# A change to a kernel

A Trainium2 kernel in Tile. Each change is traced through the code before it is run; then its result is given, and at the end why.

## The inputs

From the reference program:

~~~python
D_MODEL = 1024
BATCH = 1
SEQ = 512
DEPTH = 1
MEM_LEN = 256
EPS = 1e-6
MLA_HEADS = 8
MLA_NOPE = 64
MLA_ROPE = 32
MLA_V = 64
MLA_Q_RANK = 384
MLA_KV_RANK = 256
ROPE_THETA = 10000.0
Q_BLOCK = 128
ML_HEADS = 8
ML_DK = 64
ML_DV = 64
ML_CHUNK = 64
CONV_WIDTH = 5
MEM_HEADS = 4
MEM_HEAD_DIM = 128
MLA_WIDTH = MLA_HEADS * MLA_V
ML_WIDTH = ML_HEADS * ML_DV
MEM_WIDTH = MEM_HEADS * MEM_HEAD_DIM
N_BRANCH = 3
BRANCH_WIDTH = 512
N_ML_GATES = 4 * ML_HEADS
N_IN = N_BRANCH * D_MODEL + MLA_Q_RANK + MLA_KV_RANK + MLA_ROPE + 3 * ML_WIDTH + N_ML_GATES + MEM_WIDTH
D_FF = -(-8 * D_MODEL // (3 * 256)) * 256
kernel_name = "hybrid_mla_mlstm_memory_gated_block"
~~~

The reference program's inputs, by name, type and shape:

~~~text
x: float32 [1, 512, 1024]
mem: float32 [1, 256, 1024]
positions: int32 [1, 512]
g_mix: float32 [1, 1024]
w_in: float32 [1, 1024, 5824]
mla_g_q: float32 [1, 384]
mla_g_kv: float32 [1, 256]
mla_w_uq: float32 [1, 384, 8, 96]
mla_w_uk: float32 [1, 256, 8, 64]
mla_w_uv: float32 [1, 256, 8, 64]
ml_conv_w: float32 [1, 5, 512]
ml_w_q: float32 [1, 8, 64, 64]
ml_w_k: float32 [1, 8, 64, 64]
ml_gate_bias: float32 [1, 4, 8]
ml_g_head: float32 [1, 512]
mem_g: float32 [1, 1024]
mem_w_kv: float32 [1, 1024, 1024]
w_branch: float32 [1, 3, 512, 1024]
w_out: float32 [1, 1024, 1024]
g_ffn: float32 [1, 1024]
w_ffn_gate: float32 [1, 1024, 2816]
w_ffn_up: float32 [1, 1024, 2816]
w_ffn_down: float32 [1, 2816, 1024]
g_final: float32 [1024]
~~~

## The kernel

This version passes the check below.

~~~python
from contextlib import ExitStack
from itertools import chain
import numpy as np
import concourse.bass as bass
import concourse.tile as tile
from concourse import mybir
from concourse.masks import make_identity
from concourse._compat import with_exitstack
F32 = mybir.dt.float32
F32R = mybir.dt.float32r
I32 = mybir.dt.int32
AF = mybir.ActivationFunctionType
ALU = mybir.AluOpType
AX = mybir.AxisListType
PSUM = bass.MemoryType.PSUM
P = 128
S = 512
NT = S // P
D = 1024
KD = D // P
DFF = 2816
NF = DFF // P
MEM = 256
NMT = MEM // P
QR = 384
KVR = 256
EPS = 1e-6
MLA_SCALE = 96 ** -0.5
MEM_SCALE = 128 ** -0.5
NEG = -1.0e30
MAGIC = 12582912.0
TWO_PI = 2.0 * np.pi
def _parts(value, bits, count):
    out = []
    rest = np.longdouble(value)
    for _ in range(count):
        m, e = np.frexp(float(rest))
        q = np.floor(m * 2.0 ** bits) / 2.0 ** bits * 2.0 ** int(e)
        out.append(float(q))
        rest = rest - np.longdouble(q)
    return out
_LPI = np.longdouble("6.283185307179586476925286766559005768")
BIG_PARTS = _parts(_LPI * 4096, 7, 7)
PI_PARTS = _parts(_LPI, 12, 3)
@with_exitstack
def block_kernel(ctx, tc, x, mem, pos, inv, g_mix, mem_g, g_ffn, g_final, g_q, g_kv, gate_bias,
                 g_head, conv_w, w_zt, w_kt, w_vm, w_uq, w_uk, w_uv, w_qk,
                 w_br, w_out, w_fg, w_fu, w_fd, out):
    nc = tc.nc
    mm = nc.tensor.matmul
    V = nc.vector
    A = nc.scalar
    const = ctx.enter_context(tc.tile_pool(name="const", bufs=1))
    stage = ctx.enter_context(tc.tile_pool(name="stage", bufs=1))
    ident = const.tile([P, P], F32, name="ident")
    make_identity(nc, ident)
    mhalf = const.tile([P, 32], F32, name="mhalf")
    nc.gpsimd.memset(mhalf, -0.5)
    ones = const.tile([P, P], F32, name="ones")
    nc.gpsimd.memset(ones, 1.0)
    def bcast_rows(t, src):
        nc.gpsimd.dma_start(out=t, in_=src.partition_broadcast(P))
    def split(hi, lo, src, scale=None):
        if scale is None:
            A.activation(hi, src, AF.Copy)
            V.tensor_tensor(out=lo, in0=src, in1=hi, op=ALU.subtract)
        else:
            A.activation(hi, src, AF.Copy, scale=scale)
            V.scalar_tensor_tensor(out=lo, in0=src, scalar=scale, in1=hi, op0=ALU.mult, op1=ALU.subtract)
    def wload(src, n=1024, raw=None, into=None):
        if raw is None:
            raw = stage.tile([P, 1024], F32, name="raw", tag="raw", bufs=2)[:, :n]
            nc.sync.dma_start(out=raw, in_=src)
        hi, lo = into or [stage.tile([P, 1024], F32R, name=nm, tag=nm, bufs=3)[:, :n] for nm in ("w_hi", "w_lo")]
        split(hi, lo, raw)
        return hi, lo
    def mm3(ps, terms, start=True, stop=True):
        n = len(terms)
        for i, (wh, wl, ah, al) in enumerate(terms):
            mm(ps, wh, ah, start=start and i == 0, stop=False)
            mm(ps, wh, al, start=False, stop=False)
            mm(ps, wl, ah, start=False, stop=stop and i == n - 1)
    def bank(pool):
        return pool.tile([P, 512], F32, name=pool.name, tag=pool.name)
    def rsqrt_mean(pool, ss, n, count, tag):
        v = pool.tile([P, n], F32, name=f"{tag}_v", tag=f"{tag}_v", bufs=2)
        V.tensor_scalar(out=v, in0=ss, scalar1=1.0 / count, scalar2=EPS, op0=ALU.mult, op1=ALU.add)
        r = pool.tile([P, n], F32, name=f"{tag}_r", tag=f"{tag}_r", bufs=2)
        nc.gpsimd.tensor_tensor(out=r, in0=v, in1=mhalf[:, :n], op=ALU.pow)
        return r
    def transpose_split(pp, src, nk, hi, lo, t):
        for k0 in range(0, nk, 4):
            n = min(4, nk - k0)
            tp = pp.tile([P, 512], F32, name=pp.name, tag=pp.name)
            for k in range(n):
                nc.tensor.transpose(tp[:, k * P:(k + 1) * P], src[:, (k0 + k) * P:(k0 + k + 1) * P], ident)
            tv = tp[:, :n * P].rearrange("p (k c) -> p k c", k=n)
            split(hi[:, k0:k0 + n, t * P:(t + 1) * P], lo[:, k0:k0 + n, t * P:(t + 1) * P], tv)
    with ExitStack() as mix:
        base = tc.alloc_tile_pool(name="base", bufs=1, side="right")
        pg = tc.alloc_tile_pool(name="pg", bufs=2, space=PSUM)
        psc = tc.alloc_tile_pool(name="psc", bufs=2, space=PSUM)
        ptp = tc.alloc_tile_pool(name="ptp", bufs=2, space=PSUM)
        ppv = tc.alloc_tile_pool(name="ppv", bufs=2, space=PSUM)
        h_hi = base.tile([P, KD, S], F32R, name="h_hi")
        h_lo = base.tile([P, KD, S], F32R, name="h_lo")
        kraw = base.tile([64, S], F32, name="kraw")
        cs = base.tile([P, NT, 64], F32, name="cs")
        ccol = base.tile([P, NT, 2, 32], F32, name="ccol")
        em = base.tile([P, NT, 2, 32], F32, name="em")
        convw = base.tile([P, 4, 5], F32, name="convw")
        gh2 = base.tile([P, 4], F32, name="gh2")
        bias_t = base.tile([P, 1], F32, name="bias_t")
        gq_t = base.tile([P, 3], F32, name="gq_t")
        gkv_t = base.tile([P, 2], F32, name="gkv_t")
        dpool = ctx.enter_context(tc.tile_pool(name="dpool", bufs=1, space=bass.MemoryType.DRAM))
        a_dr = dpool.tile([8, NT, 640], F32, name="a_dr")
        def gemm_t(ps, wh, wl, nk, ah, al, w0=0):
            mm3(ps, [(wh[:, w0 + k * P:w0 + (k + 1) * P], wl[:, w0 + k * P:w0 + (k + 1) * P],
                      ah[:, k], al[:, k]) for k in range(nk)])
        Z_MISC, Z_ML, Z_CKV, Z_CQ, Z_GATE = 4, 5, 17, 19, 22
        def z_tile(idx):
            wh, wl = wload(w_zt[idx])
            ps = bank(pg)
            gemm_t(ps, wh, wl, KD, h_hi, h_lo)
            return ps
        def alloc_o(pool, name):
            return (pool.tile([P, 4, S], F32R, name=f"{name}_hi", tag="o_hi"),
                    pool.tile([P, 4, S], F32R, name=f"{name}_lo", tag="o_lo"))
        def gate(order, m, th):
            A.activation(th, z_tile(Z_GATE + order * 8 + m), AF.Tanh, scale=0.5)
            return th
        def gates(order, held):
            tiles = [o1.tile([P, 4, S], F32, name=f"th_{tag}", tag=tag) for tag in ("o_hi", "o_lo")]
            for m in range(KD):
                held[m] = gate(order, m, tiles[m // 4][:, m % 4])
                yield
        def merge_branch(order, b, o_hi, o_lo, ths):
            def gate_step(m):
                if m < KD and m not in ths:
                    ths[m] = gate(order, m, gpool.tile([P, S], F32, name="th", tag="th", bufs=3))
                    yield
            yield from gate_step(0)
            for m in range(KD):
                yield from gate_step(m + 1)
                if m % 2 == 0:
                    wb = wload(w_br[b, m // 2])
                th = ths.pop(m)
                pj = bank(pg)
                gemm_t(pj, wb[0], wb[1], 4, o_hi, o_lo, w0=(m % 2) * 512)
                if order == 0:
                    V.scalar_tensor_tensor(out=merged[:, m], in0=th, scalar=1.0, in1=pj, op0=ALU.add, op1=ALU.mult)
                else:
                    V.scalar_tensor_tensor(out=th, in0=th, scalar=1.0, in1=pj, op0=ALU.add, op1=ALU.mult)
                    nc.gpsimd.tensor_tensor(out=merged[:, m], in0=merged[:, m], in1=th, op=ALU.add)
                if order == 2:
                    split(mg_hi[:, m], mg_lo[:, m], merged[:, m], scale=0.5)
                yield
        o0 = tc.alloc_tile_pool(name="o0", bufs=1, side="right")
        mp = tc.alloc_tile_pool(name="memp", bufs=1, side="right")
        k_hi = mp.tile([P, 4, MEM], F32R, name="k_hi")
        k_lo = mp.tile([P, 4, MEM], F32R, name="k_lo")
        v_hi = mp.tile([P, NMT, 512], F32R, name="v_hi")
        v_lo = mp.tile([P, NMT, 512], F32R, name="v_lo")
        lf = tc.alloc_tile_pool(name="mlf", bufs=1)
        vhs, kls = [], []
        for i in range(2):
            vh = lf.tile([P, NT, 2, 66], F32R, name=f"vh{i}")
            vhs.append(vh)
            kls.append([lf.tile([P, S], F32R, name=f"klo{i}{u}") for u in range(2)])
        up = lf.tile([P, S + 4], F32, name="up")
        def prepare():
            for dst, src in ((bias_t, gate_bias), (convw, conv_w), (gh2, g_head), (gq_t, g_q), (gkv_t, g_kv)):
                nc.sync.dma_start(out=dst, in_=src)
            V.tensor_scalar(out=gh2, in0=gh2, scalar1=0.5, scalar2=None, op0=ALU.mult)
            nc.gpsimd.memset(up, 0.0)
            for i in range(2):
                nc.gpsimd.memset(vhs[i].rearrange("p t h c -> p (t h) c")[:, :, 64:66].bitcast(F32), 1.0)
                nc.gpsimd.memset(kls[i][0][64:128].bitcast(F32), 0.0)
                nc.gpsimd.memset(kls[i][1][0:64].bitcast(F32), 0.0)
        fronts = {}
        def front(pr):
            klo, vh = kls[pr % 2], vhs[pr % 2]
            ps = z_tile(Z_ML + 3 * pr)
            A.activation(up[:, 2:2 + S], ps, AF.Copy)
            acc = lf.tile([P, S], F32, name="acc", tag="acc", bufs=1)
            V.tensor_scalar(out=acc, in0=up[:, 0:S], scalar1=convw[:, pr, 0:1], scalar2=None, op0=ALU.mult)
            for j in range(1, 5):
                V.scalar_tensor_tensor(out=acc, in0=up[:, j:j + S], scalar=convw[:, pr, j:j + 1], in1=acc,
                                       op0=ALU.mult, op1=ALU.add)
            yield
            ps = z_tile(Z_ML + 3 * pr + 1)
            vt = lf.tile([P, S], F32, name="vt", tag="vt", bufs=1)
            A.activation(vt, ps, AF.Copy)
            tp = bank(ptp)
            for t in range(NT):
                nc.tensor.transpose(tp[:, t * P:(t + 1) * P], vt[:, t * P:(t + 1) * P], ident)
            vl = lf.tile([P, NT, 2, 64], F32R, name="vl", tag="vl", bufs=2)
            split(vh[:, :, :, 0:64], vl, tp.rearrange("p (t h c) -> p t h c", t=NT, h=2))
            th = lf.tile([P, S], F32, name="cth", tag="cth", bufs=1)
            A.activation(th, acc, AF.Tanh, scale=0.5)
            V.scalar_tensor_tensor(out=acc, in0=th, scalar=1.0, in1=acc, op0=ALU.add, op1=ALU.mult)
            c_hi = lf.tile([P, S], F32R, name="c_hi", tag="c_hi", bufs=1)
            c_lo = lf.tile([P, S], F32R, name="c_lo", tag="c_lo", bufs=1)
            split(c_hi, c_lo, acc, scale=0.5)
            wh, wl = wload(w_qk[pr], n=256)
            psq = bank(psc)
            mm3(psq, [(wh[:, 0:P], wl[:, 0:P], c_hi, c_lo)])
            psk = bank(psc)
            mm3(psk, [(wh[:, P:2 * P], wl[:, P:2 * P], c_hi, c_lo)])
            qs_, kh_ = [], []
            for u in range(2):
                own = slice(u * 64, (u + 1) * 64)
                oth = slice((1 - u) * 64, (2 - u) * 64)
                q2 = lf.tile([P, S], F32R, name="q2", tag=f"q2{u}", bufs=2)
                k2 = lf.tile([P, S], F32R, name="k2", tag=f"k2{u}", bufs=2)
                A.activation(q2[own], psq[own], AF.Copy)
                V.tensor_tensor(out=q2[oth], in0=psq[own], in1=q2[own], op=ALU.subtract)
                A.activation(k2[own], psk[own], AF.Copy, scale=0.125)
                A.activation(k2[oth], psk[own], AF.Copy, scale=0.125)
                V.scalar_tensor_tensor(out=klo[u][own], in0=psk[own], scalar=0.125, in1=k2[own],
                                       op0=ALU.mult, op1=ALU.subtract)
                qs_.append(q2)
                kh_.append(k2)
            yield
            ps = z_tile(Z_ML + 3 * pr + 2)
            tho = lf.tile([P, S], F32, name="tho", tag="tho", bufs=2)
            A.activation(tho, ps, AF.Tanh, scale=0.5)
            fronts[pr] = (qs_, kh_, klo, vh, vl, tho)
            yield
        with tc.tile_pool(name="xp", bufs=1) as xp:
            mt_hi = xp.tile([P, KD, MEM], F32R, name="mt_hi")
            mt_lo = xp.tile([P, KD, MEM], F32R, name="mt_lo")
            gx_t = xp.tile([P, KD], F32, name="gx_t")
            mg_t = xp.tile([P, KD], F32, name="mg_t")
            def load_x(src, t, eng):
                xt = xp.tile([P, D], F32, name="xt", tag="xt", bufs=6)
                eng.dma_start(out=xt, in_=src[t * P:(t + 1) * P, :])
                return xt
            nc.scalar.dma_start(out=mg_t, in_=mem_g)
            nc.scalar.dma_start(out=gx_t, in_=g_mix)
            mxs = [load_x(mem, t, nc.sync) for t in range(NMT)]
            wvs = [wload(w_vm[c]) for c in range(2)]
            raws, xs = {}, []
            for c in range(2, 4):
                raws[c] = xp.tile([P, 1024], F32, name=f"vraw{c}")
                nc.sync.dma_start(out=raws[c], in_=w_vm[c])
                xs.append(load_x(x, c - 2, nc.sync))
            xs += [load_x(x, t, nc.sync) for t in range(2, NT)]
            for k0 in range(0, KD, 2):
                tp = bank(ptp if k0 % 4 else pg)
                for k in range(2):
                    for t in range(NMT):
                        c0 = k * MEM + t * P
                        nc.tensor.transpose(tp[:, c0:c0 + P], mxs[t][:, (k0 + k) * P:(k0 + k + 1) * P], ident)
                for k in range(2):
                    split(mt_hi[:, k0 + k], mt_lo[:, k0 + k], tp[:, k * MEM:(k + 1) * MEM], scale=mg_t[:, k0 + k:k0 + k + 1])
            rm = xp.tile([P, NMT], F32, name="rm")
            for t in range(NMT):
                junk = xp.tile([P, D], F32, name="junk", tag="junk", bufs=1)
                ss = xp.tile([P, 1], F32, name="ss", tag="ss", bufs=2)
                A.activation(junk, mxs[t], AF.Square, accum_out=ss)
                V.tensor_copy(rm[:, t:t + 1], rsqrt_mean(xp, ss, 1, D, "n"))
            for t in range(NT):
                junk = xp.tile([P, D], F32, name="junk", tag="junk", bufs=1)
                ss = xp.tile([P, 1], F32, name="ss", tag="ss", bufs=2)
                A.activation(junk, xs[t], AF.Square, accum_out=ss)
                r = rsqrt_mean(xp, ss, 1, D, "n")
                if t % 2:
                    A.activation(xs[t], xs[t], AF.Copy, scale=r)
                else:
                    V.tensor_scalar(out=xs[t], in0=xs[t], scalar1=r, scalar2=None, op0=ALU.mult)
            vps = [bank(psc) for _ in range(NMT)]
            for c in range(4):
                wh, wl = wvs[c] if c < 2 else wload(w_vm[c], raw=raws[c])
                for t in range(NMT):
                    ts = slice(t * P, (t + 1) * P)
                    mm3(vps[t], [(mt_hi[:, 2 * c + k, ts], mt_lo[:, 2 * c + k, ts],
                                  wh[:, k * 512:(k + 1) * 512], wl[:, k * 512:(k + 1) * 512]) for k in range(2)],
                        start=c == 0, stop=c == 3)
            rbc = xp.tile([P, MEM], F32, name="rbc")
            tp = bank(pg)
            for t in range(NMT):
                rb = xp.tile([P, P], F32, name="rb", tag="rb", bufs=2)
                V.tensor_scalar(out=rb, in0=ones, scalar1=rm[:, t:t + 1], scalar2=None, op0=ALU.mult)
                nc.tensor.transpose(tp[:, t * P:(t + 1) * P], rb, ident)
            A.activation(rbc, tp[:, :MEM], AF.Copy)
            for t in range(NMT):
                split(v_hi[:, t], v_lo[:, t], vps[t], scale=rm[:, t:t + 1])
            for h in range(4):
                for k in (2 * h, 2 * h + 1):
                    tp = bank(ptp)
                    for t in range(NT):
                        nc.tensor.transpose(tp[:, t * P:(t + 1) * P], xs[t][:, k * P:(k + 1) * P], ident)
                    split(h_hi[:, k], h_lo[:, k], tp, scale=gx_t[:, k:k + 1])
                wh, wl = wload(w_kt[h])
                ps = bank(pg)
                gemm_t(ps[:, :MEM], wh, wl, KD, mt_hi, mt_lo)
                kf = xp.tile([P, MEM], F32, name="kf", tag="kf", bufs=2)
                V.tensor_tensor(out=kf, in0=ps[:, :MEM], in1=rbc, op=ALU.mult)
                split(k_hi[:, h], k_lo[:, h], kf)
            prepare()
        def gate_chain():
            fp = mq
            G, F = slice(64, 96), slice(96, 128)
            t1 = fp.tile([P, S], F32, name="t1")
            t2 = fp.tile([P, S], F32, name="t2")
            t3 = fp.tile([P, S], F32, name="t3")
            gi = fp.tile([P, S], F32, name="gi")
            ps = z_tile(Z_MISC)
            A.activation(kraw, ps[0:64], AF.Copy)
            V.tensor_scalar(out=gi[64:128], in0=ps[64:128], scalar1=bias_t[64:128], scalar2=None, op0=ALU.add)
            yield
            V.scalar_tensor_tensor(out=t1[F], in0=gi[F], scalar=-1.0, in1=gi[F], op0=ALU.mult, op1=ALU.max)
            A.activation(t1[F], t1[F], AF.Exp, scale=-1.0)
            V.tensor_scalar(out=t2[F], in0=t1[F], scalar1=1.0, scalar2=None, op0=ALU.add)
            A.activation(t3[F], t2[F], AF.Ln)
            V.scalar_tensor_tensor(out=t2[F], in0=t2[F], scalar=-1.0, in1=t1[F], op0=ALU.add, op1=ALU.subtract)
            V.tensor_tensor(out=t3[F], in0=t3[F], in1=t2[F], op=ALU.subtract)
            lg, zero = t1, t2
            V.scalar_tensor_tensor(out=lg[G], in0=gi[F], scalar=0.0, in1=t3[F], op0=ALU.min, op1=ALU.subtract)
            nc.gpsimd.memset(zero[G], 0.0)
            yield
            for d in range(2):
                rev = slice(None, None, -1 if d else 1)
                mrow = fp.tile([P, S], F32, name="mrow", tag="mrow", bufs=1)
                V.tensor_tensor_scan(out=mrow[G, rev], data0=lg[G, rev], data1=gi[G, rev],
                                     initial=NEG, op0=ALU.add, op1=ALU.max)
                crow = fp.tile([P, S], F32, name="crow", tag="crow", bufs=1)
                hs = slice(64 + 8 * d, 72 + 8 * d)
                for j in range(NT):
                    js = slice(j * P, (j + 1) * P)
                    r0, r1 = (0, (j + 1) * P) if d else (j * P, S)
                    nf = S - j * P
                    c0, c1 = (nf, 640) if d else (0, nf)
                    brel = fp.tile([P, S], F32, name="brel", tag="brel", bufs=2)
                    bv = brel[:, r0:r1]
                    V.tensor_tensor_scan(out=bv[G, rev], data0=lg[:, r0:r1][G, rev], data1=zero[G, 0:r1 - r0],
                                         initial=0.0, op0=ALU.add, op1=ALU.add)
                    V.tensor_tensor(out=crow[G, js], in0=gi[G, js], in1=brel[G, js], op=ALU.subtract)
                    V.tensor_tensor(out=bv[G], in0=bv[G], in1=mrow[G, r0:r1], op=ALU.subtract)
                    nc.gpsimd.dma_start(out=a_dr[:, j, c0:c1], in_=brel[hs, r0:r1])
                    if j % 2:
                        yield
                for src, dst in ((crow, ccol), (mrow, em)):
                    tp = bank(ptp)
                    for t in range(NT):
                        nc.tensor.transpose(tp[:, t * 32:(t + 1) * 32], src[G, t * P:(t + 1) * P], ident[G, G])
                    tv = tp[:, :NT * 32].rearrange("p (t r) -> p t r", t=NT)
                    if src is crow:
                        A.activation(dst[:, :, d], tv, AF.Copy)
                    else:
                        A.activation(dst[:, :, d], tv, AF.Exp, scale=-1.0)
                yield
        om_hi, om_lo = alloc_o(o0, "om")
        def rope_angles():
            pos_i = mq.tile([P, NT], I32, name="pos_i")
            nc.gpsimd.dma_start(out=pos_i, in_=pos)
            inv_b = mq.tile([P, 16], F32, name="inv_b")
            bcast_rows(inv_b, inv)
            pos_f = mq.tile([P, NT], F32, name="pos_f")
            V.tensor_copy(pos_f, pos_i)
            def small(name):
                return mq.tile([P, NT, 16], F32, name=name)
            ang = small("ang")
            V.tensor_tensor(out=ang, in0=pos_f.unsqueeze(2).to_broadcast([P, NT, 16]),
                            in1=inv_b.unsqueeze(1).to_broadcast([P, NT, 16]), op=ALU.mult)
            def nearest(dst, src, c):
                V.tensor_scalar(out=dst, in0=src, scalar1=c, scalar2=MAGIC, op0=ALU.mult, op1=ALU.add)
                V.tensor_scalar(out=dst, in0=dst, scalar1=-MAGIC, scalar2=None, op0=ALU.add)
            def take(dst, k, c, src):
                V.scalar_tensor_tensor(out=dst, in0=k, scalar=-c, in1=src, op0=ALU.mult, op1=ALU.add)
            kh, kl, r_, t_ = small("kh"), small("kl"), small("r_"), small("t_")
            nearest(kh, ang, float(1.0 / (4096 * TWO_PI)))
            take(r_, kh, BIG_PARTS[0], ang)
            take(r_, kh, BIG_PARTS[1], r_)
            take(r_, kh, BIG_PARTS[2], r_)
            take(t_, kh, BIG_PARTS[3], r_)
            take(t_, kh, BIG_PARTS[4], t_)
            nearest(kl, t_, float(1.0 / TWO_PI))
            take(r_, kl, PI_PARTS[0], r_)
            take(r_, kh, BIG_PARTS[3], r_)
            take(r_, kh, BIG_PARTS[4], r_)
            take(r_, kl, PI_PARTS[1], r_)
            take(r_, kh, BIG_PARTS[5], r_)
            take(r_, kh, BIG_PARTS[6], r_)
            take(r_, kl, PI_PARTS[2], r_)
            nearest(kl, r_, float(1.0 / TWO_PI))
            for c in PI_PARTS:
                take(r_, kl, c, r_)
            V.tensor_scalar(out=r_, in0=r_, scalar1=3.1415925, scalar2=-3.1415925, op0=ALU.min, op1=ALU.max)
            V.scalar_tensor_tensor(out=t_, in0=r_, scalar=-1.0, in1=r_, op0=ALU.mult, op1=ALU.max)
            half_pi = mq.tile([P, 1], F32, name="half_pi")
            nc.gpsimd.memset(half_pi, float(np.pi / 2))
            c2, s2 = cs[:, :, 0:32], cs[:, :, 32:64]
            for u in range(2):
                A.activation(c2[:, :, u * 16:(u + 1) * 16], t_, AF.Sin, bias=half_pi, scale=-1.0)
            A.activation(s2[:, :, 0:16], r_, AF.Sin, scale=-1.0)
            A.activation(s2[:, :, 16:32], r_, AF.Sin)
            yield
        def mem_units():
            pss = {0: z_tile(0)}
            for h in range(4):
                q_hi = mq.tile([P, S], F32R, name="q_hi", tag="q_hi", bufs=2)
                q_lo = mq.tile([P, S], F32R, name="q_lo", tag="q_lo", bufs=2)
                split(q_hi, q_lo, pss[h], scale=MEM_SCALE)
                if h < 3:
                    pss[h + 1] = z_tile(h + 1)
                pt_hi = mq.tile([P, NMT, S], F32R, name="pt_hi", tag="pt_hi", bufs=1)
                pt_lo = mq.tile([P, NMT, S], F32R, name="pt_lo", tag="pt_lo", bufs=1)
                for half in range(2):
                    pn = []
                    for q in range(2):
                        qs = slice((2 * half + q) * P, (2 * half + q + 1) * P)
                        sc = bank(psc)
                        mm3(sc[:, :MEM], [(q_hi[:, qs], q_lo[:, qs], k_hi[:, h], k_lo[:, h])])
                        pn.append(softmax_rows(nc, mq, sc[:, :MEM], MEM, 4))
                    tp = bank(ptp)
                    for mt in range(NMT):
                        for q in range(2):
                            nc.tensor.transpose(tp[:, mt * 256 + q * P:mt * 256 + (q + 1) * P],
                                                pn[q][:, mt * P:(mt + 1) * P], ident)
                    hs = slice(half * 256, (half + 1) * 256)
                    split(pt_hi[:, :, hs], pt_lo[:, :, hs], tp.rearrange("p (m c) -> p m c", m=NMT))
                    if half == 0:
                        yield
                pv = bank(ppv)
                mm3(pv, [(v_hi[:, mt, h * P:(h + 1) * P], v_lo[:, mt, h * P:(h + 1) * P], pt_hi[:, mt], pt_lo[:, mt])
                         for mt in range(NMT)])
                split(om_hi[:, h], om_lo[:, h], pv)
                yield
        def head(pr, u, hn):
            qs_, kh_, klo, vh, vl, _ = fronts[pr]
            h = 2 * pr + u
            pvs = [bank(ppv) for _ in range(2)]
            st = {}
            def make(j):
                e = lp.tile([P, 640], F32, name="e", tag="e", bufs=3)
                nc.sync.dma_start(out=e, in_=a_dr[h, j].partition_broadcast(P))
                sc = bank(psc)
                js = slice(j * P, (j + 1) * P)
                mm(sc, kh_[u][:, js], qs_[u], start=True, stop=False)
                mm(sc, klo[u][:, js], qs_[u], start=False, stop=True)
                nf = S - j * P
                for d, c0, n, t0 in ((0, 0, nf, j * P), (1, nf, (j + 1) * P, 0)):
                    row = d * 8 + h
                    A.activation(e[:, c0:c0 + n], e[:, c0:c0 + n], AF.Exp, bias=ccol[:, j, d, row:row + 1])
                    dg = e[:, 0:P] if d == 0 else e[:, 640 - P:640]
                    sgn = 1 if d == 0 else -1
                    nc.gpsimd.affine_select(out=dg, in_=dg, pattern=[[sgn, P]], compare_op=ALU.is_ge,
                                            fill=0.0, base=0, channel_multiplier=-sgn)
                    V.tensor_tensor(out=e[:, c0:c0 + n], in0=e[:, c0:c0 + n], in1=sc[:, t0:t0 + n], op=ALU.mult)
                s_hi = lp.tile([P, 640], F32R, name="s_hi", tag="s_hi", bufs=2)
                s_lo = lp.tile([P, 640], F32R, name="s_lo", tag="s_lo", bufs=2)
                split(s_hi, s_lo, e)
                st[j] = (s_hi, s_lo, nf)
            def use(j, d, first, last):
                s_hi, s_lo, nf = st[j]
                c0, n, t0 = (0, nf, j * P) if d == 0 else (nf, (j + 1) * P, 0)
                pv = pvs[d]
                mm(pv[0:66, t0:t0 + n], vh[:, j, u], s_hi[:, c0:c0 + n], start=first, stop=False)
                mm(pv[0:64, t0:t0 + n], vl[:, j, u], s_hi[:, c0:c0 + n], start=False, stop=False)
                mm(pv[0:66, t0:t0 + n], vh[:, j, u], s_lo[:, c0:c0 + n], start=False, stop=last)
            make(0)
            make(3)
            use(0, 0, True, False)
            use(3, 1, True, False)
            use(0, 1, False, False)
            use(3, 0, False, False)
            make(1)
            make(2)
            use(1, 0, False, False)
            use(1, 1, False, False)
            use(2, 0, False, True)
            use(2, 1, False, True)
            yield
            hh = []
            for d in range(2):
                nt_ = lp.tile([66, S], F32, name="nt_", tag="nt_", bufs=2)
                A.activation(nt_, pvs[d][0:66], AF.Copy)
                tp = bank(ptp)
                for t in range(NT):
                    nc.tensor.transpose(tp[:, t * 66:(t + 1) * 66], nt_[:, t * P:(t + 1) * P], ident[0:66, 0:66])
                tv = tp[:, :NT * 66].rearrange("p (t c) -> p t c", t=NT)
                dn = lp.tile([P, NT], F32, name="dn", tag="dn", bufs=2)
                V.tensor_copy(dn, tv[:, :, 64])
                V.scalar_tensor_tensor(out=dn, in0=dn, scalar=-1.0, in1=dn, op0=ALU.mult, op1=ALU.max)
                V.tensor_tensor(out=dn, in0=dn, in1=em[:, :, d, d * 8 + h], op=ALU.max)
                V.reciprocal(dn, dn)
                ht = lp.tile([P, NT, 64], F32, name="ht", tag="ht", bufs=2)
                V.tensor_tensor(out=ht, in0=tv[:, :, 0:64], in1=dn.unsqueeze(2).to_broadcast([P, NT, 64]), op=ALU.mult)
                hh.append(ht)
            V.tensor_tensor(out=hn[:, :, u], in0=hh[0], in1=hh[1], op=ALU.add)
            yield
        def finish_pair(pr, hn, o_hi, o_lo):
            tho = fronts[pr][5]
            sq = lp.tile([P, NT * 2, 64], F32, name="sq", tag="sq", bufs=1)
            hv = hn.rearrange("p t u c -> p (t u) c")
            A.activation(sq, hv, AF.Square)
            ss = lp.tile([P, 8], F32, name="ss8", tag="ss8", bufs=2)
            V.tensor_reduce(out=ss, in_=sq, axis=AX.X, op=ALU.add)
            r = rsqrt_mean(lp, ss, 8, 64, "h")
            V.tensor_tensor(out=hv, in0=hv, in1=r.unsqueeze(2).to_broadcast([P, 8, 64]), op=ALU.mult)
            tp = bank(ptp)
            for t in range(NT):
                nc.tensor.transpose(tp[:, t * P:(t + 1) * P], hn[:, t].rearrange("p u c -> p (u c)"), ident)
            V.scalar_tensor_tensor(out=tho, in0=tho, scalar=1.0, in1=tp, op0=ALU.add, op1=ALU.mult)
            split(o_hi[:, pr], o_lo[:, pr], tho, scale=gh2[:, pr:pr + 1])
        def ml_units(o_hi, o_lo):
            for pr in range(4):
                nxt = front(pr + 2) if pr < 2 else iter(())
                hn = lp.tile([P, NT, 2, 64], F32, name="hn", tag="hn", bufs=2)
                for u in range(2):
                    for _ in head(pr, u, hn):
                        yield
                finish_pair(pr, hn, o_hi, o_lo)
                for _ in nxt:
                    yield
        def run(main, fill, ratio, acc=0.0):
            for _ in main:
                acc += ratio
                while acc >= 1.0:
                    acc -= 1.0
                    next(fill, None)
        mq = tc.alloc_tile_pool(name="mema", bufs=1)
        early = chain(gate_chain(), front(0), rope_angles(), front(1))
        run(mem_units(), early, 1.75)
        for _ in early:
            pass
        mq.release()
        mp.release()
        o1 = tc.alloc_tile_pool(name="o1", bufs=1, side="right")
        gpool = tc.alloc_tile_pool(name="gpool", bufs=1, side="right")
        merged = gpool.tile([P, KD, S], F32, name="merged")
        lp = tc.alloc_tile_pool(name="ml", bufs=1)
        ob_hi, ob_lo = alloc_o(o1, "ob")
        held = {}
        fill = chain(merge_branch(0, 2, om_hi, om_lo, {}), merge_branch(1, 1, ob_hi, ob_lo, {}), gates(2, held))
        run(ml_units(ob_hi, ob_lo), fill, 0.5)
        for _ in range(7):
            next(fill, None)
        lp.release()
        lf.release()
        cqkv = tc.alloc_tile_pool(name="cqkv", bufs=1)
        cq_hi = cqkv.tile([P, 3, S], F32R, name="cq_hi")
        cq_lo = cqkv.tile([P, 3, S], F32R, name="cq_lo")
        ck_hi = cqkv.tile([P, 2, S], F32R, name="ck_hi")
        ck_lo = cqkv.tile([P, 2, S], F32R, name="ck_lo")
        kk = [[cqkv.tile([P, S], F32R, name=f"kk{u}{w}") for w in range(2)] for u in range(2)]
        tabs = [cqkv.tile([P, S], F32, name=f"tab{i}") for i in range(2)]
        def latent_units():
          with tc.tile_pool(name="rope", bufs=1) as rp:
            def sums(sq, i, sqs):
                if i:
                    V.tensor_tensor(out=sqs, in0=sqs, in1=sq, op=ALU.add)
            def factor(sqs, count, tag):
                tp = bank(ptp)
                for t in range(NT):
                    mm(tp[:, 2 * t:2 * t + 2], sqs[:, t * P:(t + 1) * P], ones[:, 0:2], start=True, stop=True)
                ss = rp.tile([P, NT], F32, name=f"ss{tag}")
                V.tensor_copy(ss, tp[:, :2 * NT].rearrange("p (t c) -> p t c", c=2)[:, :, 0])
                return rsqrt_mean(rp, ss, NT, count, tag)
            raws, sqs = [], None
            for i in range(2):
                ps = z_tile(Z_CKV + i)
                sq = rp.tile([P, S], F32, name="sq", tag="sq", bufs=2)
                A.activation(sq, ps, AF.Square)
                sqs = sqs or sq
                sums(sq, i, sqs)
                raw = rp.tile([P, S], F32, name=f"craw{i}")
                V.tensor_scalar(out=raw, in0=ps, scalar1=gkv_t[:, i:i + 1], scalar2=None, op0=ALU.mult)
                raws.append(raw)
                yield
            rk = factor(sqs, KVR, "k")
            rbc = bank(ptp)
            for t in range(NT):
                rb = rp.tile([P, P], F32, name="rb", tag="rb", bufs=2)
                V.tensor_scalar(out=rb, in0=ones, scalar1=rk[:, t:t + 1], scalar2=None, op0=ALU.mult)
                nc.tensor.transpose(rbc[:, t * P:(t + 1) * P], rb, ident)
            for i in range(2):
                V.tensor_tensor(out=raws[i], in0=raws[i], in1=rbc, op=ALU.mult)
                split(ck_hi[:, i], ck_lo[:, i], raws[i])
            sqs = None
            for i in range(3):
                ps = z_tile(Z_CQ + i)
                sq = rp.tile([P, S], F32, name="sq", tag="sq", bufs=2)
                A.activation(sq, ps, AF.Square)
                sqs = sqs or sq
                sums(sq, i, sqs)
                split(cq_hi[:, i], cq_lo[:, i], ps, scale=gq_t[:, i:i + 1])
                if i == 0:
                    sel = rp.tile([64, 4, 32], F32, name="sel")
                    V.tensor_tensor(out=sel[:, 0], in0=ident[0:64, 0:32], in1=ident[0:64, 32:64], op=ALU.add)
                    V.tensor_copy(sel[:, 1:4], sel[:, 0:1].to_broadcast([64, 3, 32]))
                    tp = bank(ptp)
                    for t in range(NT):
                        nc.tensor.transpose(tp[0:64, t * P:(t + 1) * P], cs[:, t], ident)
                    V.tensor_tensor(out=kraw, in0=kraw, in1=tp[0:64], op=ALU.mult)
                    kro = bank(psc)
                    mm(kro, sel.rearrange("p a b -> p (a b)"), kraw, start=True, stop=True)
                    for u in range(2):
                        rs = slice((1 - u) * 64, (2 - u) * 64)
                        split(kk[u][0][rs], kk[u][1][rs], kro[rs])
                yield
            rq = factor(sqs, QR, "q")
            for i in range(2):
                tb = rp.tile([P, NT, P], F32, name=f"tb{i}")
                nc.gpsimd.memset(tb, MLA_SCALE)
                o = 64 if i == 0 else 0
                V.tensor_scalar(out=tb[:, :, o:o + 64], in0=cs, scalar1=MLA_SCALE, scalar2=None, op0=ALU.mult)
                tp = bank(ptp)
                for t in range(NT):
                    V.tensor_scalar(out=tb[:, t], in0=tb[:, t], scalar1=rq[:, t:t + 1], scalar2=None, op0=ALU.mult)
                    nc.tensor.transpose(tp[:, t * P:(t + 1) * P], tb[:, t], ident)
                A.activation(tabs[i], tp, AF.Copy)
            yield
        def mla_units(o_hi, o_lo):
            with tc.tile_pool(name="mla", bufs=1) as ap:
                vv = None
                for pr in range(4):
                    wk = wload(w_uk[pr], n=256)
                    kp = bank(psc)
                    gemm_t(kp, wk[0], wk[1], 2, ck_hi, ck_lo)
                    for u in range(2):
                        rs = slice(u * 64, (u + 1) * 64)
                        split(kk[u][0][rs], kk[u][1][rs], kp[rs])
                    if pr % 2 == 0:
                        wv = wload(w_uv[pr // 2], n=512)
                        vv = ap.tile([P, NT, 4, P], F32R, name="vv", tag="vv", bufs=1)
                        for t in range(NT):
                            ts = slice(t * P, (t + 1) * P)
                            ps = bank(psc)
                            mm3(ps[:, :256], [(ck_hi[:, k, ts], ck_lo[:, k, ts], wv[0][:, k * 256:(k + 1) * 256],
                                               wv[1][:, k * 256:(k + 1) * 256]) for k in range(2)])
                            pvw = ps[:, :256].rearrange("p (h c) -> p h c", h=4)
                            split(vv[:, t, :, 0:64], vv[:, t, :, 64:128], pvw)
                    yield
                    for u in range(2):
                        h = 2 * pr + u
                        wq = wload(w_uq[h], n=384)
                        ps = bank(psc)
                        gemm_t(ps, wq[0], wq[1], 3, cq_hi, cq_lo)
                        qa = ap.tile([P, S], F32, name="pn", tag="pn", bufs=3)
                        V.tensor_tensor(out=qa, in0=ps, in1=tabs[u], op=ALU.mult)
                        q_hi = ap.tile([P, S], F32R, name="qh", tag="qh", bufs=2)
                        q_lo = ap.tile([P, S], F32R, name="ql", tag="ql", bufs=2)
                        split(q_hi, q_lo, qa)
                        for half in range(2):
                            pn = []
                            for q in range(2):
                                qs = slice((2 * half + q) * P, (2 * half + q + 1) * P)
                                sc = bank(psc)
                                mm3(sc, [(q_hi[:, qs], q_lo[:, qs], kk[u][0], kk[u][1])])
                                pn.append(softmax_rows(nc, ap, sc, S, 3))
                            pt_hi = ap.tile([P, NT, 256], F32R, name="pth", tag="pth", bufs=2)
                            pt_lo = ap.tile([P, NT, 256], F32R, name="ptl", tag="ptl", bufs=2)
                            for kt in range(0, NT, 2):
                                tp = bank(ptp)
                                for c in range(2):
                                    for q in range(2):
                                        nc.tensor.transpose(tp[:, c * 256 + q * P:c * 256 + (q + 1) * P],
                                                            pn[q][:, (kt + c) * P:(kt + c + 1) * P], ident)
                                split(pt_hi[:, kt:kt + 2], pt_lo[:, kt:kt + 2], tp.rearrange("p (c q) -> p c q", c=2))
                            pv = bank(ppv)
                            for kt in range(NT):
                                vs = vv[:, kt, (pr % 2) * 2 + u]
                                mm(pv[:, :256], vs, pt_hi[:, kt], start=kt == 0, stop=False)
                                mm(pv[:, :256], vs, pt_lo[:, kt], start=False, stop=kt == NT - 1)
                            ov = ap.tile([P, 256], F32, name="ov", tag="ov", bufs=2)
                            rs = slice(u * 64, (u + 1) * 64)
                            hs = slice(half * 256, (half + 1) * 256)
                            A.activation(ov[rs], pv[64:128, :256], AF.Copy)
                            V.tensor_tensor(out=ov[rs], in0=pv[0:64, :256], in1=ov[rs], op=ALU.add)
                            split(o_hi[rs, pr, hs], o_lo[rs, pr, hs], ov[rs])
                            yield
        run(latent_units(), fill, 0.0)
        for _ in range(2):
            next(fill, None)
        oa_hi, oa_lo = alloc_o(o0, "oa")
        run(mla_units(oa_hi, oa_lo), fill, 1.1)
        for _ in fill:
            pass
        cqkv.release()
        for pool in (ppv, ptp, psc):
            pool.release()
        po = tc.alloc_tile_pool(name="po", bufs=4, space=PSUM)
        pt = tc.alloc_tile_pool(name="pt", bufs=2, space=PSUM)
        mpool = mix.enter_context(tc.tile_pool(name="mpool", bufs=1))
        mg_hi = mpool.tile([P, KD, S], F32R, name="mg_hi")
        mg_lo = mpool.tile([P, KD, S], F32R, name="mg_lo")
        wo_t = [[mpool.tile([P, 1024], F32R, name=f"wo{c}{i}") for i in range(2)] for c in range(4)]
        for _ in merge_branch(2, 0, oa_hi, oa_lo, held):
            pass
        for pool in (gpool, o1, o0, base):
            pool.release()
        keep = ctx.enter_context(tc.tile_pool(name="keep", bufs=1, side="right"))
        hp = tc.alloc_tile_pool(name="hp", bufs=1, side="right")
        gff_b = hp.tile([P, D], F32, name="gff_b")
        bcast_rows(gff_b, g_ffn)
        gfin_b = keep.tile([P, D], F32, name="gfin_b")
        bcast_rows(gfin_b, g_final)
        x2 = [keep.tile([P, D], F32, name=f"x2_{t}") for t in range(NT)]
        for t in range(NT):
            nc.gpsimd.dma_start(out=x2[t], in_=x[t * P:(t + 1) * P, :])
        h2_hi = hp.tile([P, KD, S], F32R, name="h2_hi")
        h2_lo = hp.tile([P, KD, S], F32R, name="h2_lo")
        H = D // 2
        def out_mm(ps, c0, n, w, k0, t, ah, al, start, stop):
            ts = slice(t * P, (t + 1) * P)
            mm3(ps[:, :n], [(ah[:, k0 + k, ts], al[:, k0 + k, ts], w[0][:, k * H + c0:k * H + c0 + n],
                             w[1][:, k * H + c0:k * H + c0 + n]) for k in range(2)], start=start, stop=stop)
        def add_part(ps, t, c0, n, ss):
            xs = x2[t][:, c0:c0 + n]
            V.tensor_tensor(out=xs, in0=ps, in1=xs, op=ALU.add)
            junk = keep.tile([P, H], F32, name="junk", tag="junk", bufs=2)[:, :n]
            A.activation(junk, xs, AF.Square, accum_out=ss)
        def rms(ssum, base_v):
            v = keep.tile([P, 1], F32, name="f_v", tag="f_v", bufs=2)
            V.tensor_scalar(out=v, in0=ssum, scalar1=1.0 / D, scalar2=base_v, op0=ALU.mult, op1=ALU.add)
            r = keep.tile([P, 1], F32, name="f_r", tag="f_r", bufs=2)
            nc.gpsimd.tensor_tensor(out=r, in0=v, in1=mhalf[:, :1], op=ALU.pow)
            return r
        def partial(ssum, base_v):
            v = keep.tile([P, 1], F32, name="f_p", tag="f_p", bufs=2 * NT)
            V.tensor_scalar(out=v, in0=ssum, scalar1=1.0 / D, scalar2=base_v, op0=ALU.mult, op1=ALU.add)
            return v
        def projection(banks, w, nch, tail, ah, al, hold, early, done):
            vs = []
            for half in range(2):
                parts = [[(bank(p), 0, H)] for p in banks[half]] + [None] * half
                if half:
                    parts[-1] = [(bank(p), c0, H // 2) for p, c0 in zip(banks[2], (0, H // 2))]
                lead = nch if half == 0 else nch - tail
                for c in range(lead):
                    wc = wload(w[half, c])
                    for t in range(NT):
                        for part in parts[t]:
                            out_mm(*part, wc, 2 * c, t, ah, al, c == 0, c == nch - 1)
                if half == 0:
                    for t in range(NT):
                        ss = keep.tile([P, 1], F32, name="ssx", tag="ssx", bufs=2 * NT)
                        add_part(parts[t][0][0], t, 0, H, ss)
                        vs.append(partial(ss, EPS))
                        early(t)
                else:
                    wcs = hold(lead)
                    for t in range(NT):
                        for part in parts[t]:
                            for i, c in enumerate(range(lead, nch)):
                                out_mm(*part, wcs[i], 2 * c, t, ah, al, c == 0, c == nch - 1)
                            ps, c0, n = part
                            ss = keep.tile([P, 1], F32, name="ssx", tag="ssx", bufs=2 * NT)
                            add_part(ps[:, :n], t, H + c0, n, ss)
                            if c0 + n < H:
                                vs[t] = partial(ss, vs[t])
                        done(t, rms(ss, vs[t]))
        def hold_out(lead):
            return [wload(w_out[1, c], into=wo_t[c]) for c in range(lead, 4)]
        def to_h2(t, r):
            xn = hp.tile([P, D], F32, name="xn", tag="xn", bufs=2)
            for u in range(2):
                us = slice(u * H, (u + 1) * H)
                V.scalar_tensor_tensor(out=xn[:, us], in0=x2[t][:, us], scalar=r, in1=gff_b[:, us], op0=ALU.mult, op1=ALU.mult)
            transpose_split(pt, xn, KD, h2_hi, h2_lo, t)
        projection(((po,) * 4, (po,) * 3, (po, pg)), w_out, 4, 4, mg_hi, mg_lo, hold_out, lambda t: None, to_h2)
    fin = ctx.enter_context(tc.tile_pool(name="fin", bufs=1))
    act_hi = fin.tile([P, NF, S], F32R, name="act_hi")
    act_lo = fin.tile([P, NF, S], F32R, name="act_lo")
    for f in range(NF):
        pss = []
        ws = [wload(w[f]) for w in (w_fg, w_fu)]
        pss = [bank(pg), bank(po)]
        nsp = 2 if f < 2 else 1
        for q in range(nsp):
            cs = slice(q * S // nsp, (q + 1) * S // nsp)
            for ps, (wh, wl) in zip(pss, ws):
                mm3(ps[:, cs], [(wh[:, k * P:(k + 1) * P], wl[:, k * P:(k + 1) * P], h2_hi[:, k, cs], h2_lo[:, k, cs])
                                for k in range(KD)])
        th = fin.tile([P, S], F32, name="th", tag="th", bufs=2)
        A.activation(th, pss[0], AF.Tanh, scale=0.5)
        V.scalar_tensor_tensor(out=th, in0=th, scalar=1.0, in1=pss[0], op0=ALU.add, op1=ALU.mult)
        V.tensor_tensor(out=th, in0=th, in1=pss[1], op=ALU.mult)
        split(act_hi[:, f], act_lo[:, f], th, scale=0.5)
    hp.release()
    last = tc.alloc_tile_pool(name="last", bufs=1, side="right")
    wd_t = [[last.tile([P, 1024], F32R, name=f"wd{c}{i}") for i in range(2)] for c in range(3)]
    xg = [last.tile([P, D], F32, name=f"xg{t}") for t in range(NT)]
    def hold_down(lead):
        return [wload(w_fd[1, c], into=wd_t[c - lead]) for c in range(lead, NF // 2)]
    def gain_low(t):
        nc.gpsimd.tensor_tensor(out=xg[t][:, :H], in0=x2[t][:, :H], in1=gfin_b[:, :H], op=ALU.mult)
    def store(t, r):
        rows = slice(t * P, (t + 1) * P)
        A.activation(xg[t][:, :H], xg[t][:, :H], AF.Copy, scale=r)
        nc.scalar.dma_start(out=out[rows, :H], in_=xg[t][:, :H])
        V.scalar_tensor_tensor(out=xg[t][:, H:], in0=x2[t][:, H:], scalar=r, in1=gfin_b[:, H:], op0=ALU.mult, op1=ALU.mult)
        nc.sync.dma_start(out=out[rows, H:], in_=xg[t][:, H:])
    projection(((po,) * 4, (pg, pg, pt), (pt, po)),
               w_fd, NF // 2, 3, act_hi, act_lo, hold_down, gain_low, store)
    for pool in (last, pt, po, pg):
        pool.release()
def softmax_rows(nc, pool, sc, n, bufs):
    nm = pool.tile([P, 1], F32, name="nm", tag="nm", bufs=4)
    nc.vector.tensor_reduce(out=nm, in_=sc, axis=AX.X, op=ALU.max, negate=True)
    pn = pool.tile([P, n], F32, name="pn", tag="pn", bufs=bufs)
    sm = pool.tile([P, 1], F32, name="sm", tag="sm", bufs=4)
    nc.scalar.activation(pn, sc, AF.Exp, bias=nm, accum_out=sm)
    rs = pool.tile([P, 1], F32, name="rs", tag="rs", bufs=4)
    nc.vector.reciprocal(rs, sm)
    nc.scalar.activation(pn, pn, AF.Copy, scale=rs)
    return pn
def kernel(**inputs):
    import concourse.bacc as bacc
    from concourse.bass_utils import run_bass_kernel_spmd
    g = {k: np.asarray(v) for k, v in inputs.items()}
    f = np.float32
    def tiles(w, n):
        k, c = w.shape
        return w.reshape(k // P, P, c // n, n).transpose(2, 1, 0, 3).reshape(c // n, P, (k // P) * n)
    def rows(w, n):
        k, c = w.shape
        return w.reshape(k // (n * P), n, P, c).transpose(0, 2, 1, 3).reshape(k // (n * P), P, n * c)
    w_in = g["w_in"][0]
    cuts = np.cumsum([0, 3 * D, QR, KVR, 32, 512, 512, 512, 32, 512])
    z_gate, z_cq, z_ckv, z_kr, z_mu, z_mv, z_mo, z_mg, z_mq = (w_in[:, cuts[i]:cuts[i + 1]] for i in range(9))
    mg = z_mg.reshape(D, 2, 2, 8)
    pad = np.zeros((D, 16), f)
    misc = np.concatenate([z_kr, z_kr[:, 16:], z_kr[:, :16], mg[:, :, 0].reshape(D, 16), pad,
                           mg[:, :, 1].reshape(D, 16), pad], 1)
    gb = g["ml_gate_bias"][0].reshape(2, 2, 8)
    bias = np.concatenate([np.zeros(64, f), gb[:, 0].reshape(16), pad[0], gb[:, 1].reshape(16), pad[0]])
    ml = [tiles(w, P) for w in (z_mu, z_mv, z_mo)]
    w_zt = np.concatenate([tiles(z_mq, P), tiles(misc, P), np.stack(ml, 1).reshape(12, P, 1024), tiles(z_ckv, P), tiles(z_cq, P)]
                          + [tiles(z_gate[:, b * D:(b + 1) * D], P) for b in (2, 1, 0)])
    w_kv = g["mem_w_kv"][0]
    uq = g["mla_w_uq"][0]
    nope, rope = uq[:, :, :64], uq[:, :, 64:]
    swap = np.concatenate([rope[:, :, 16:], rope[:, :, :16]], 2)
    w_uq = np.concatenate([tiles(np.concatenate([a[:, h] for a in ((nope, rope, swap) if h % 2 == 0 else (rope, swap, nope))],
                                                1), P) for h in range(8)])
    uk = g["mla_w_uk"][0].reshape(2, P, 4, P)
    uv = g["mla_w_uv"][0].reshape(2, P, 2, 256)
    qk = np.zeros((4, P, 2, P), f)
    for i, nm in enumerate(("ml_w_q", "ml_w_k")):
        w = g[nm][0]
        for h in range(8):
            u = slice((h % 2) * 64, (h % 2) * 64 + 64)
            qk[h // 2, u, i, u] = w[h]
    w_br = np.stack([tiles(g["w_branch"][0, b], P).reshape(4, 2, P, 512).transpose(0, 2, 1, 3).reshape(4, P, 1024)
                     for b in range(3)])
    fd = g["w_ffn_down"][0]
    wo = g["w_out"][0]
    arrays = {
        "x": g["x"][0], "mem": g["mem"][0], "pos": g["positions"][0].reshape(NT, P).T,
        "inv": (f(10000.0) ** (-np.arange(16, dtype=f) / f(16))).astype(f),
        "g_mix": g["g_mix"][0].reshape(KD, P).T, "mem_g": g["mem_g"][0].reshape(KD, P).T, "g_ffn": g["g_ffn"][0], "g_final": g["g_final"],
        "g_q": g["mla_g_q"][0].reshape(3, P).T, "g_kv": g["mla_g_kv"][0].reshape(2, P).T, "gate_bias": bias.reshape(P, 1),
        "g_head": g["ml_g_head"][0].reshape(4, P).T,
        "conv_w": g["ml_conv_w"][0].reshape(5, 4, P).transpose(2, 1, 0),
        "w_zt": w_zt,
        "w_kt": tiles(w_kv[:, :512], P), "w_vm": rows(w_kv[:, 512:], 2),
        "w_uq": w_uq, "w_uk": uk.transpose(2, 1, 0, 3).reshape(4, P, 256), "w_uv": uv.transpose(2, 1, 0, 3).reshape(2, P, 512),
        "w_qk": qk.reshape(4, P, 256), "w_br": w_br,
        "w_out": np.stack([rows(wo[:, :512], 2), rows(wo[:, 512:], 2)]),
        "w_fg": tiles(g["w_ffn_gate"][0], P), "w_fu": tiles(g["w_ffn_up"][0], P),
        "w_fd": np.stack([rows(fd[:, :512], 2), rows(fd[:, 512:], 2)]),
    }
    arrays = {k: np.ascontiguousarray(v) for k, v in arrays.items()}
    nc = bacc.Bacc("TRN2", target_bir_lowering=False, num_devices=1)
    args = [nc.dram_tensor(f"{k}_d", a.shape, mybir.dt.from_np(a.dtype), kind="ExternalInput").ap() for k, a in arrays.items()]
    y = nc.dram_tensor("y_d", (S, D), F32, kind="ExternalOutput").ap()
    with tile.TileContext(nc, schedule_with_timeline_sim=True) as tc:
        block_kernel(tc, *args, y)
    r = run_bass_kernel_spmd(nc, [{f"{k}_d": a for k, a in arrays.items()}], core_ids=[0])
    return r.results[0]["y_d"].reshape(1, S, D)
~~~

## The check

Each version is built for the chip and then run in the instruction-level simulator with its race detector on. The run must end, and the outputs must be finite and agree with the reference within bounds. A version can fail by a data race, a semaphore race, a deadlock, NaN or inf, wrong values, a read of memory that it has not written, or a refusal by the build. The simulator fills memory that was never written with NaN and refuses most reads of bytes that still belong to an earlier tile. Tile gives a tile its slot at its first write; tiles of one tag take their slots in the order in which the code first writes them, while other ready work may be reordered; a deadlock over slots is found when the kernel is built.

## Change 1, to the kernel above

~~~diff
--- before.py
+++ after.py
@@ -99,9 +99,9 @@
     with ExitStack() as mix:
         base = tc.alloc_tile_pool(name="base", bufs=1, side="right")
         pg = tc.alloc_tile_pool(name="pg", bufs=2, space=PSUM)
-        psc = tc.alloc_tile_pool(name="psc", bufs=2, space=PSUM)
+        psc = tc.alloc_tile_pool(name="psc", bufs=3, space=PSUM)
         ptp = tc.alloc_tile_pool(name="ptp", bufs=2, space=PSUM)
-        ppv = tc.alloc_tile_pool(name="ppv", bufs=2, space=PSUM)
+        ppv = tc.alloc_tile_pool(name="ppv", bufs=1, space=PSUM)
         h_hi = base.tile([P, KD, S], F32R, name="h_hi")
         h_lo = base.tile([P, KD, S], F32R, name="h_lo")
         kraw = base.tile([64, S], F32, name="kraw")
~~~

### Trace

1. The diff has one hunk with two altered lines, both PSUM pools opened at the start of the `mix` block.
   - `psc` goes from `bufs=2` to `bufs=3`. It has one tag, `pool.name`, and each tile is `[P, 512]` F32, which is 2048 bytes or one bank.
   - `ppv` goes from `bufs=2` to `bufs=1`, with the same kind of tag and tile. No shape, index or engine changes.

2. Is there room in PSUM? The pools take `pg` 2, `psc` 3, `ptp` 2 and `ppv` 1, so 8 banks. The Trainium skill's PSUM page gives 8 banks of 2 KiB per partition, so they fit exactly. Later `ppv`, `ptp` and `psc` are released in the reverse of their opening order, which frees 1+2+3 = 6 banks. `po` (4) and `pt` (2) take those 6 beside `pg`. No build refusal comes from space.

3. `psc` with a third slot: who uses it? `front` holds `psq` and `psk` together; `vps` holds two across `c` in 0..3; `sc` holds one at a time in the score loops. Every holder worked from two slots' worth of simultaneous tiles, and a third slot only delays reuse. Each first matmul has `start=True`, so a bank reached in another order has its bits cleared first. This closes.

4. `ppv` users one by one. In `mem_units`, `pv = bank(ppv)` is written by `mm3` and read by `split(om_hi[:, h], om_lo[:, h], pv)`. One tile is live per `h`. For h=0 the bank is taken, read and released; h=1 then waits for that release, and h=3 is the same. No later access of the older tile exists. This closes with a loss of overlap only.

5. In `mla_units`, `pv` is written over `kt` 0..3, then read by `A.activation(ov[rs], pv[64:128, :256], AF.Copy)` and by the `V.tensor_tensor` after it. One tile is live per half, and the next half needs nothing from an unwritten bank. This closes too.

6. In `head`, `pvs = [bank(ppv) for _ in range(2)]` makes two tiles of the same tag. The first writes are `use(0, 0, True, False)` for `pvs[0]` and `use(3, 1, True, False)` for `pvs[1]`. With one slot, `pvs[1]` can be written only after `pvs[0]` is released, and a release depends on all accessors of the tile. Those are `use(0,0)`, `use(3,0)`, `use(1,0)`, `use(2,0)` and `A.activation(nt_, pvs[d][0:66], AF.Copy)` at d=0.

7. Can the scheduler rescue this by running all direction-0 work first? The question turns on what `use(1,0)` and `use(2,0)` read. They read `st[1]` and `st[2]`, whose tiles come from `s_hi = lp.tile(..., tag="s_hi", bufs=2)` and the same for `s_lo`. The order of first writes is j = 0, 3, 1, 2.
   - `make(0)` takes slot 0 and `make(3)` takes slot 1.
   - `use(0,0)` runs into the only `ppv` bank, and `use(3,0)` could be pulled forward, since it reads only `st[3]` and writes `pvs[0]`.
   - `make(1)` reaches `split(s_hi, s_lo, e)` and needs a free `s_hi` slot. Slot 0 is freed after both `use(0,0)` and `use(0,1)`; slot 1 is freed after both `use(3,0)` and `use(3,1)`.

8. Following the wait: `use(0,1)` and `use(3,1)` both write `pvs[1]`, which has no bank. The bank comes back after `use(1,0)`, which reads `s_hi` of j=1, which waits for `use(0,1)` or `use(3,1)`. The chain is closed: `pvs[1]` slot → release of `pvs[0]` → `use(1,0)` → `s_hi` of j=1 → release of `s_hi` of j=0 or j=3 → a write to `pvs[1]`. No reordering of ready work opens it, because either choice of `s_hi` slot leads to the same bank.

9. Could the filler work free anything? `merge_branch` and `gates` use `pg`, `gpool`, `o1` and stage tiles, never `ppv` or `s_hi`. Nor does `front(pr + 2)` touch them. The cycle stands at pr=0, u=0, the first head. Everything ahead of it, such as `mem_units`, can be scheduled.

10. Weighing: the cycle is certain on every schedule and lies over tile slots, so it should show while the kernel is being built, before any value or race could be examined. The enlarged `psc` pool and the 8-bank sum show no fault. The forecast is a deadlock in the first call of `head`, with `pvs[1]` waiting for the single `ppv` slot.

Verdict before the run: it deadlocks (chance of passing: 2 in 100).

### Result

The version deadlocked.

~~~text
DeadlockException: Deadlock detected!
Tile ppv_1425 (needed by I-1459, InstMatmult from kernel.py::461) is waiting for a slot of tag 'ppv' (without tag= or offset=, a tile's tag is its name) of pool 'ppv' (bufs=1); all of that tag's slots are held by ppv_1424.
Tile s_hi_1479 (needed by I-1481, InstActivation from kernel.py::65) is waiting for a slot of tag 's_hi' (without tag= or offset=, a tile's tag is its name) of pool 'ml' (bufs=2); all of that tag's slots are held by s_hi_1437, s_hi_1452.
Tile e_1589 (needed by I-1590, InstDMACopy from kernel.py::439) is waiting for a slot of tag 'e' (without tag= or offset=, a tile's tag is its name) of pool 'ml' (bufs=3); all of that tag's slots are held by e_1468, e_1483, e_1574.
Tile psc_1829 (needed by I-1830, InstMatmult from kernel.py::80) is waiting for a slot of tag 'psc' (without tag= or offset=, a tile's tag is its name) of pool 'psc' (bufs=3); all of that tag's slots are held by psc_1591, psc_1618, psc_1633.
Tile tho_1902 (needed by I-1903, InstActivation from kernel.py::228) is waiting for a slot of tag 'tho' (without tag= or offset=, a tile's tag is its name) of pool 'mlf' (bufs=2); all of that tag's slots are held by tho_1179, tho_1407.
Tile c_hi_2314 (needed by I-2316, InstActivation from kernel.py::68) is waiting for a slot of tag 'c_hi' (without tag= or offset=, a tile's tag is its name) of pool 'mlf' (bufs=1); all of that tag's slots are held by c_hi_1819.
Tile vt_2301 (needed by I-2302, InstActivation from kernel.py::194) is waiting for a slot of tag 'vt' (without tag= or offset=, a tile's tag is its name) of pool 'mlf' (bufs=1); all of that tag's slots are held by vt_1806.
Tile w_hi_2381 (needed by I-2383, InstActivation from kernel.py::65) is waiting for a slot of tag 'w_hi' (without tag= or offset=, a tile's tag is its name) of pool 'stage' (bufs=3); all of that tag's slots are held by w_hi_1825, w_hi_2320, w_hi_2348.
[cut]
~~~

## Trying a fix

Steps 6 to 8 found it: ppv_1424 is `pvs[0]`, which holds the only `ppv` slot, and ppv_1425 is `pvs[1]`; s_hi_1479 belongs to j=1, s_hi_1437 and s_hi_1452 to j=0 and j=3. The second accumulator needs its own bank; `psc` has a third.

~~~diff
--- before.py
+++ after.py
@@ -433,5 +433,5 @@
             qs_, kh_, klo, vh, vl, _ = fronts[pr]
             h = 2 * pr + u
-            pvs = [bank(ppv) for _ in range(2)]
+            pvs = [bank(ppv), bank(psc)]
             st = {}
             def make(j):
~~~

Both changed lines stay, and the sum stays at 8 banks. `pvs[1]` is first written after the `sc` tiles of j=0 and j=3 and takes one `psc` slot; j=1 and j=2 then have the other two. `use(3, 1, True, False)` covers 512 columns with `start=True`. `front` takes its two banks after both heads have been evacuated. The risk is an unforeseen slot cycle, which code order appears to exclude. Chance of passing: 94 in 100.

The patched version passed the check.

The run confirms the cure, with both changed lines kept, in the simulator only; the patched version was not run on a chip. It does not show which slot `pvs[1]` takes. While `pvs[1]` is open, score tiles in `head` have two `psc` slots, as many as before change 1. "`front` takes its two banks after both heads have been evacuated" holds in code order for `front(pr + 2)` only: `front(0)` and `front(1)` come before any head.

## Why change 1 failed

The deciding rule is in the check's text and the message: a tile takes its slot at its first write, and a full tag waits for a release. Before the change the second `ppv` slot protected `head`, since `use(3, 1, True, False)` could open `pvs[1]` while `pvs[0]` was still accumulating. With it, the two `s_hi` slots came free in turn. The waits on `e`, `psc`, `tho`, `c_hi`, `vt` and `w_hi` likely queue up behind the cycle.

On a chip. The build stops while the instructions are being ordered, so no program exists and nothing reaches a chip.

The trace in hindsight. The forecast was right. Steps 6 to 8 decided it. Recounted, the banks are 2+3+2+1 = 8, and the later release frees 1+2+3 = 6 for `po` 4 and `pt` 2. Steps 4 and 5, one `ppv` bank in `mem_units` and in `mla_units`, are borne out by the patched version, which runs both parts with `ppv` at 1 and `psc` at 3. Step 3 holds for the users it lists; in the patched version `head` also keeps `pvs[1]` in `psc`, and that passed too.

To carry over. When a change lowers the `bufs` of a pool, count the tiles of each of its tags that are open together. If there are more than the new `bufs`, check that the earlier ones can be released without anything that waits for a write to a later one, directly or, as here, through the slots of another tag.
